# A change to a kernel

A Trainium2 kernel in Tile. Each change is traced through the code before it is run; then its result is given, and at the end why.

## The inputs

From the reference program:

~~~python
D_MODEL = 1024
BATCH = 1
SEQ = 1024
DEPTH = 1
GRID_W = 64
CTX_LEN = 256
DN_HEADS = 4
DN_HEAD_DIM = 128
DN_WIDTH = DN_HEADS * DN_HEAD_DIM
SHORT_CONV = 5
CHUNK = 64
POOL_GROUPS = 4
POOL_WINDOWS = (2, 4, 8, 16)
POOL_WIDTH = D_MODEL - DN_WIDTH
POOL_GROUP_DIM = POOL_WIDTH // POOL_GROUPS
MIX_WIDTH = DN_WIDTH + POOL_WIDTH
D_FF = 128 * ((8 * D_MODEL // 3 + 127) // 128)
FFN_CONV = 3
N_MOD = 6
NORM_EPS = 1e-6
Q_OFF = 0
K_OFF = DN_WIDTH
V_OFF = 2 * DN_WIDTH
Z_OFF = 3 * DN_WIDTH
GATE_OFF = 4 * DN_WIDTH
POOL_OFF = GATE_OFF + 4 * DN_HEADS
IN_COLS = POOL_OFF + POOL_WIDTH
kernel_name = 'hymba_gdn_pool_convffn_dit_block'
_drawn_inputs = setup_inputs
def setup_inputs(seed: int = 0) -> dict:
    key = jax.random.key(seed)
    ks = jax.random.split(key, 21)
    f32 = jnp.float32
    def nrm(k, shape, scale):
        return jax.random.normal(k, shape, f32) * scale
    dt = jnp.exp(jax.random.uniform(ks[13], (DEPTH, 2, DN_HEADS), f32,
                                    minval=math.log(1e-3), maxval=math.log(1e-1)))
    return {
        'x': nrm(ks[0], (BATCH, SEQ, D_MODEL), 1.0),
        'c': nrm(ks[1], (BATCH, D_MODEL), 1.0),
        'ctx': nrm(ks[2], (BATCH, CTX_LEN, D_MODEL), 1.0),
        'c_ctx': nrm(ks[3], (D_MODEL,), 1.0),
        'w_mod': nrm(ks[4], (DEPTH, D_MODEL, N_MOD * D_MODEL), 0.5 * D_MODEL ** -0.5),
        'b_mod': nrm(ks[5], (DEPTH, N_MOD * D_MODEL), 0.02),
        'g_pre_mix': 1.0 + nrm(ks[6], (DEPTH, D_MODEL), 0.05),
        'g_post_mix': 1.0 + nrm(ks[7], (DEPTH, D_MODEL), 0.05),
        'g_pre_ffn': 1.0 + nrm(ks[8], (DEPTH, D_MODEL), 0.05),
        'g_post_ffn': 1.0 + nrm(ks[9], (DEPTH, D_MODEL), 0.05),
        'w_in': nrm(ks[10], (DEPTH, D_MODEL, IN_COLS), D_MODEL ** -0.5),
        'conv_qkv': nrm(ks[11], (DEPTH, SHORT_CONV, 3 * DN_WIDTH), SHORT_CONV ** -0.5),
        'a_log': jnp.log(jax.random.uniform(ks[12], (DEPTH, 2, DN_HEADS), f32, minval=1.0, maxval=16.0)),
        'dt_bias': jnp.log(jnp.expm1(dt)),
        'o_norm': 1.0 + nrm(ks[14], (DEPTH, DN_HEAD_DIM), 0.05),
        'pool_w': nrm(ks[15], (DEPTH, POOL_GROUPS, POOL_GROUP_DIM, POOL_GROUP_DIM), POOL_GROUP_DIM ** -0.5),
        'pool_scale': 1.0 + nrm(ks[16], (DEPTH, POOL_WIDTH), 0.05),
        'w_out': nrm(ks[17], (DEPTH, MIX_WIDTH, D_MODEL), MIX_WIDTH ** -0.5),
        'w_up': nrm(ks[18], (DEPTH, D_MODEL, 2 * D_FF), D_MODEL ** -0.5),
        'conv_ffn': nrm(ks[19], (DEPTH, FFN_CONV, D_FF), FFN_CONV ** -0.5),
        'w_down': nrm(ks[20], (DEPTH, D_FF, D_MODEL), D_FF ** -0.5),
    }
def setup_inputs(seed=0):
    import zlib
    import numpy as np
    out = dict(_drawn_inputs(seed))
    spreads = {}
    factors = {'ctx': 6.143,
     'c_ctx': 8.0,
     'g_pre_mix': 3.021,
     'g_post_mix': 3.736,
     'g_pre_ffn': 3.001,
     'g_post_ffn': 3.801,
     'o_norm': 6.792,
     'pool_scale': 4.34}
    for name, (base, spread) in spreads.items():
        noise = np.random.default_rng([zlib.crc32(name.encode()), seed]).standard_normal(out[name].shape)
        drawn = base * np.exp(spread * noise) if base else spread * noise
        out[name] = jnp.asarray(drawn.astype(out[name].dtype))
    for name, factor in factors.items():
        out[name] = (out[name] * factor).astype(out[name].dtype)
    return out
~~~

## The kernel

This version passes the check below. Parts that the changes do not touch are left out, as marked.

~~~python
from contextlib import ExitStack
import numpy as np
import concourse.bass as bass
import concourse.tile as tile
from concourse import mybir
from concourse._compat import with_exitstack
F32 = mybir.dt.float32
F32R = mybir.dt.float32r
I32 = mybir.dt.int32
AF = mybir.ActivationFunctionType
ALU = mybir.AluOpType
PSUM = bass.MemoryType.PSUM
DRAM = bass.MemoryType.DRAM
P = 128
D = 1024
KT = D // P
T = 1024
NT = T // P
TC = 256
NTC = TC // P
NH = 4
NF = 22
WINDOWS = (2, 4, 8, 16)
GW = 64
GR = T // GW
EPS = 1e-6
# ... lines 27 to 36 left out
def kernel_body(ctx: ExitStack, tc: tile.TileContext, I, out):
    nc = tc.nc
    V, S, G, TE = nc.vector, nc.scalar, nc.gpsimd, nc.tensor
    const = ctx.enter_context(tc.tile_pool(name="const", bufs=1, side="left"))
    dram = ctx.enter_context(tc.tile_pool(name="dram", bufs=1, space=DRAM))
# ... lines 42 to 59 left out
        for _ in range(3):
# ... lines 61 to 65 left out
    blk_i = [dram.tile([2, 4, 8, 32, 32], F32, name=f"blk_i{h}") for h in range(5)]
    blk_x = [dram.tile([2, 4, 8, 32, 32], F32, name=f"blk_x{h}") for h in range(5)]
    blk_t = [dram.tile([2, 4, 8, 32, 32], F32, name=f"blk_t{h}") for h in range(5)]
    qkvd = [[dram.tile([P, T], F32, name=f"qkvd{h}_{i}") for i in range(3)] for h in range(NH)]
    zdram = [dram.tile([P, T], F32, name=f"zdram{h}") for h in range(NH)]
    mixh = [dram.tile([NT, P, P], F32, name=f"mixh{h}") for h in range(NH)]
    mixp = [dram.tile([NT, P, P], F32, name=f"mixp{h}") for h in range(4)]
# ... lines 73 to 77 left out
    a2 = const.tile([P, 8], F32, name="a2")
    ssq = const.tile([P, 16], F32, name="ssq")
# ... lines 80 to 91 stand in the diff
    hctx, dctx, st, st2 = ExitStack(), ExitStack(), ExitStack(), ExitStack()
    hp = hctx.enter_context(tc.tile_pool(name="hT", bufs=1, side="right", reuse_waits="tile"))
    h_hi = hp.tile([P, KT, T], F32R, name="h_hi")
    h_lo = hp.tile([P, KT, T], F32R, name="h_lo")
    wp = hctx.enter_context(tc.tile_pool(name="win", bufs=3, side="right", reuse_waits="tile"))
    da = dctx.enter_context(tc.tile_pool(name="dna", bufs=2, side="left", reuse_waits="tile"))
    cp = st.enter_context(tc.tile_pool(name="hc", bufs=1, side="left", reuse_waits="tile"))
    c_hi = cp.tile([P, KT, TC], F32R, name="c_hi")
    c_lo = cp.tile([P, KT, TC], F32R, name="c_lo")
    gsb = cp.tile([P, TC + T], F32, name="gsb")
    xp = st2.enter_context(tc.tile_pool(name="xload", bufs=1, side="left", reuse_waits="tile"))
# ... lines 103 to 105 left out
        ps = pa([P, 512])
# ... lines 107 to 116 left out
    S.dma_start(out=xc, in_=I["ctx"].rearrange("(t p) d -> p t d", p=P))
    S.dma_start(out=cst, in_=I["consts"])
    S.dma_start(out=gv, in_=I["gatevec"].partition_broadcast(P))
    S.dma_start(out=wg, in_=I["w_gate"])
# ... lines 121 to 123 left out
            w = xp.tile([P, 4, 512], F32, name="w_mod", bufs=3)
# ... lines 125 to 128 left out
    for cg in (2, 3, 0, 1):
# ... lines 130 to 138 left out
            sq = xp.tile([P, D], mybir.dt.bfloat16, name="sq")
# ... lines 140 to 165 left out
    def gate_tables(who, nt, o):
# ... lines 167 to 170 left out
        ps = pb([P, nt, 16])
# ... lines 172 to 180 left out
        S.activation(e, e, AF.Exp, scale=-1.0)
# ... lines 182 to 197 left out
        cum, eg, neg, etg, etot = tl("ncum"), tl("eg"), tl("neg"), tl("etg"), tl("etot")
# ... lines 199 to 210 left out
        gt[who] = dict(beta=beta, ncum=cum, eg=eg, neg=neg, etg=etg, etot=etot, gd=gd)
    S.activation(gv[:, 0, :], gv[:, 0, :], AF.Exp)
    V.tensor_scalar(gv[:, 0, :], gv[:, 0, :], -1.0, None, ALU.mult)
    gate_tables("c", NTC, 0)
# ... lines 215 to 221 stand in the diff
            split(whi, wlo, w)
# ... lines 223 to 254 stand in the diff
            xv = xp.tile([P, D], F32, name="xv", bufs=5)
            nc.sync.dma_start(out=xv, in_=xsrc[t])
            xt.append(xv)
        token_stats(xt[4 * hf:4 * hf + 4], 4 * hf)
        gps = pa([P, 512])
        make_hT(xt[4 * hf:4 * hf + 4], h_hi, h_lo, 512 * hf, 0, gps)
# ... lines 261 to 264 left out
    nt, ng, GT = 8, 2, 4
    dp = dctx.enter_context(tc.tile_pool(name="dn", bufs=1, side="left", reuse_waits="tile"))
    pctx = ExitStack()
    pp = pctx.enter_context(tc.tile_pool(name="dnp", bufs=1, side="right", reuse_waits="tile"))
    Ut = [dp.tile([P, 8, 64], F32, name=f"U{d}") for d in range(2)]
    for d in range(2):
        G.memset(Ut[d], 0.0)
    raws = [pp.tile([P, T + 4], F32, name=f"raw{i}") for i in range(2)]
# ... lines 273 to 275 left out
    rawc = [0]
    state = {}
    def t4(name):
        return pp.tile([P, T], F32, name=name, tag="t4", bufs=3)
    def head_tables(who, h):
        tb = gt[who]
        names = ("beta", "ncum", "eg", "neg", "etg", "etot")
        if who == "c":
            r = {n: tb[n].rearrange("p (d h) t -> p d (h t)", d=2) for n in names}
            r["gd"] = tb["gd"].rearrange("(d h) t -> d (h t)", d=2)
        else:
            r = {n: tb[n].rearrange("p (d h) t -> p d h t", d=2)[:, :, h, :] for n in names}
            r["gd"] = tb["gd"].rearrange("(d h) t -> d h t", d=2)[:, h, :]
        return r
    def dn_tok(kq, vT, tb, hasq):
        sk = dp.tile([P, 8], F32, name="sk", bufs=3)
        sq_ = dp.tile([P, 8], F32, name="sqq", bufs=3) if hasq else None
        ktok, vr = [], []
        for i in range(ng):
            ps = pb([P, GT, P])
            for t in range(GT):
                TE.transpose(ps[:, t, :], kq[:, 0, (i * GT + t) * P:(i * GT + t + 1) * P], ident)
            kt = dp.tile([P, GT, P], F32, name="ktok", bufs=4)
            S.copy(kt, ps)
            for t in range(GT):
# ... lines 301 to 306 stand in the diff
        bp = dp.tile([P, 2, 8], F32, name="bp", bufs=3)
        btg = dp.tile([P, 2, 8], F32, name="btg", bufs=3)
        V.tensor_scalar(ske, sk, EPS, None, ALU.add)
        rsqrt(sr, ske, nt)
        V.tensor_tensor(rc, sr, sr, ALU.mult)
        V.tensor_tensor(sr, sr, ske, ALU.mult)
# ... lines 313 to 326 stand in the diff
                for t in range(GT):
# ... lines 328 to 359 stand in the diff
                                           ALU.mult, ALU.mult)
                for q in range(4):
# ... lines 362 to 368 stand in the diff
        B = pp.tile([P, 32, 32], F32, name="sB")
        X = pp.tile([P, 32, 32], F32, name="sX")
        tmp = pp.tile([P, 256], F32, name="stmp")
        for d in range(2):
            nc.sync.dma_start(out=X[32 * d:32 * d + 32], in_=v[0][d])
# ... lines 374 to 385 stand in the diff
        S.copy(B[:n], X[:n].rearrange("p r c -> p c r"))
# ... lines 387 to 485 stand in the diff
        rs = dp.tile([P, 4], F32, name="ors", bufs=2)
        for i, t in enumerate(tiles):
            jk = dp.tile([P, P], mybir.dt.bfloat16, name="jk", bufs=2)
            S.activation(jk, otiles[t], AF.Square, accum_out=ss[:, i:i + 1])
# ... lines 490 to 496 stand in the diff
        for i, t in enumerate(tiles):
            z = dp.tile([P, P], F32, name="z", bufs=3)
# ... lines 499 to 573 stand in the diff
            dst = rbuf[:, 0:n] if 2 * s < w else m.rearrange("p (r c) -> p r c", c=GW)
            V.tensor_tensor(dst, rbuf[:, 0:n], rbuf[:, s:s + n], ALU.add)
            s *= 2
        for hf in range(2):
            hs = slice(512 * hf, 512 * hf + 512)
            inv = dp.tile([P, 512], F32, name="inv", tag="N", bufs=8)
# ... lines 580 to 584 left out
            split(mh, ml, m[:, hs])
            ps = pb([P, 512])
            for i, (a, b) in enumerate(((pwh, mh), (pwh, ml), (pwl, mh))):
                TE.matmul(ps, lhsT=a, rhs=b, start=(i == 0), stop=(i == 2))
            y = dp.tile([P, 4, P], F32, name="py", tag="A", bufs=4)
            S.activation(y.rearrange("p t c -> p (t c)"), ps, AF.Copy, scale=sm[:, SM_PSC + gi:SM_PSC + gi + 1])
# ... lines 591 to 604 stand in the diff
        V.tensor_tensor(ggc[:, 0], mod[:, 16:24, 0], sm[:, SM_GPOST:SM_GPOST + 8], ALU.mult)
        V.tensor_tensor(ggc[:, 1], mod[:, 40:48, 0], sm[:, SM_GPOSTF:SM_GPOSTF + 8], ALU.mult)
        gp = pb([P, P])
        TE.transpose(gp[:16, :], ggc.rearrange("p a k -> p (a k)"), ident)
        ggs = wp.tile([16, P], F32, name="ggs", tag="w_lo")
# ... lines 610 to 632 stand in the diff
    wop = wo_ctx.enter_context(tc.tile_pool(name="wo", bufs=1, side="right", reuse_waits="tile"))
    wo_hi = wop.tile([P, KT, D], F32R, name="wo_hi")
    wo_lo = wop.tile([P, KT, D], F32R, name="wo_lo")
    yp = wop.tile([P, NT, D], F32, name="yp")
# ... lines 637 to 667 stand in the diff
    h2_hi = h2p.tile([P, KT, T], F32R, name="h2_hi")
    h2_lo = h2p.tile([P, KT, T], F32R, name="h2_lo")
    wf_ctx = ExitStack()
    wf = wf_ctx.enter_context(tc.tile_pool(name="wfin", bufs=1, side="left", reuse_waits="tile"))
# ... lines 672 to 681 left out
        ps = [pa([P, 512]) for _ in range(2)]
# ... lines 683 to 687 left out
        sq = wf.tile([P, D], F32, name="ysq", bufs=1)
        ss = small.tile([P, 1], F32, name="yss")
        rs = small.tile([P, 1], F32, name="yrs")
        S.activation(sq, y, AF.Square, accum_out=ss)
# ... lines 692 to 696 left out
        S.activation(sq, y, AF.Square, accum_out=ss)
# ... lines 698 to 700 left out
        for hf in range(2):
# ... lines 702 to 711 left out
    fp = fctx.enter_context(tc.tile_pool(name="ffn", bufs=2, side="right", reuse_waits="tile"))
# ... lines 713 to 719 left out
    def split_w(src, shape, tag, bufs):
        w = fp.tile(shape, F32, name="f_st", tag="f_st", bufs=3)
        nc.sync.dma_start(out=w, in_=src)
        whi = fp.tile(shape, F32R, name=f"{tag}h", bufs=bufs)
        wlo = fp.tile(shape, F32R, name=f"{tag}l", bufs=bufs)
        split(whi, wlo, w)
        return whi, wlo
    ends = {0: 1}
    f = 1
    while f < NF:
        n = 2 if NF - f != 3 else 3
# ... lines 731 to 750 stand in the diff
        dw[f] = split_w(I["w_down"][f * P:(f + 1) * P, :], [P, D], "wd", 3)
        if f not in ends:
            continue
        fs = range(f - ends[f] + 1, f + 1)
# ... lines 755 to 761 stand in the diff
                        TE.matmul(ps[g], lhsT=a[:, ts], rhs=b[:, 512 * g:512 * g + 512],
                                  start=(ff == fs[0] and i == 0), stop=(ff == fs[-1] and i == 2))
            for g in range(2):
                av = acc[:, t, 512 * g:512 * g + 512]
                if f == 0:
                    S.copy(av, ps[g])
                else:
                    V.tensor_tensor(av, ps[g], av, ALU.add)
            if last:
                x1 = fp.tile([P, D], F32, name="x1", tag="f_st", bufs=3)
                nc.sync.dma_start(out=x1, in_=x1d[t])
                sq = fp.tile([P, D], F32, name="sqo", tag="sg", bufs=2)
# ... lines 774 to 776 left out
                V.tensor_scalar(ss, ss, 1.0 / D, EPS, ALU.mult, ALU.add)
                rsqrt(rs, ss, 1)
                V.scalar_tensor_tensor(sq, acc[:, t, :], rs, gg2, ALU.mult, ALU.mult)
                G.tensor_tensor(sq, sq, x1, ALU.add)
                nc.sync.dma_start(out=out[t * P:(t + 1) * P, :], in_=sq)
    fctx.close()
# ... lines 783 to 788 stand in the diff
    i = np.arange(P)
    c = np.zeros((P, C_N), np.float32)
    c[:, C_ID:C_ID + P] = np.eye(P)
# ... lines 792 to 797 left out
    for g, w in enumerate(WINDOWS):
        left = w // 2
# ... lines 800 to 804 left out
def _lay(inp):
# ... lines 806 to 812 left out
    w_in, w_mod = a["w_in"][0], a["w_mod"][0]
    wg = np.zeros((P, KT, 32), np.float32)
    wg[:, :, :16] = w_in[:, 2048:2064].reshape(KT, P, 16).transpose(1, 0, 2)
    consts, inv = _consts()
    return {
# ... lines 818 to 824 stand in the diff
def kernel(**inputs):
    import concourse.bacc as bacc
    from concourse.bass_utils import run_bass_kernel_spmd
# ... lines 828 to 838 left out
~~~

## The check

Each version is built for the chip and then run in the instruction-level simulator with its race detector on. The run must end, and the outputs must be finite and agree with the reference within bounds. A version can fail by a data race, a semaphore race, a deadlock, NaN or inf, wrong values, a read of memory that it has not written, or a refusal by the build. The simulator fills memory that was never written with NaN and refuses most reads of bytes that still belong to an earlier tile. Tile gives a tile its slot at its first write; tiles of one tag take their slots in the order in which the code first writes them, while other ready work may be reordered; a deadlock over slots is found when the kernel is built.

## Change 1, to the kernel above

~~~diff
--- before.py
+++ after.py
@@ -80,12 +80,15 @@
     rstd = const.tile([P, 16], F32, name="rstd")
     sh1 = mod[:, 0:8, :]
     bm = sm[:, SM_BMOD:SM_BMOD + 48]
-    psA = ctx.enter_context(tc.tile_pool(name="psA", bufs=3, space=PSUM))
-    psB = ctx.enter_context(tc.tile_pool(name="psB", bufs=5, space=PSUM))
+    psA = ctx.enter_context(tc.tile_pool(name="psA", bufs=2, space=PSUM))
+    psB = ctx.enter_context(tc.tile_pool(name="psB", bufs=2, space=PSUM))
+    psC = ctx.enter_context(tc.tile_pool(name="psC", bufs=4, space=PSUM))
     def pa(shape):
         return psA.tile(shape, F32, name="pa", tag="pa")
     def pb(shape):
         return psB.tile(shape, F32, name="pb", tag="pb")
+    def pc(shape):
+        return psC.tile(shape, F32, name="pc", tag="pc")
     def split(dst_hi, dst_lo, src):
         S.copy(dst_hi, src)
         V.tensor_tensor(dst_lo, src, dst_hi.bitcast(F32), ALU.subtract)
@@ -215,7 +218,7 @@
     def load_split(src):
         his, los = [], []
         for j in range(2):
-            w = wp.tile([P, 4, P], F32, name="w_st", bufs=2)
+            w = wp.tile([P, 4, P], F32, name="w_st", bufs=4)
             nc.sync.dma_start(out=w, in_=src[:, 4 * j:4 * j + 4])
             whi = wp.tile([P, 4, P], F32R, name="w_hi")
             wlo = wp.tile([P, 4, P], F32R, name="w_lo")
@@ -223,32 +226,38 @@
             his.append(whi)
             los.append(wlo)
         return his, los
-    def gemm_T(whi, wlo, hi, lo, n):
-        pss = [pa([P, min(512, n)]) for _ in range((n + 511) // 512)]
-        for k in range(KT):
-            for i, (a, b) in enumerate(((whi, hi), (whi, lo), (wlo, hi))):
-                for g, ps in enumerate(pss):
-                    w = ps.shape[1]
-                    TE.matmul(ps, lhsT=(a[k // 4][:, k % 4, :] if isinstance(a, list) else a[:, k, :]),
-                              rhs=b[:, k, g * 512:g * 512 + w],
-                              start=(k == 0 and i == 0), stop=(k == KT - 1 and i == 2))
-        return pss
-    def conv_silu(pss, j, dst, n, rw):
+    def gemm_T(whi, wlo, hi, lo, n, evict, pool=pa):
+        for g in range((n + 511) // 512):
+            w = min(512, n)
+            ps = pool([P, w])
+            gs = slice(g * 512, g * 512 + w)
+            for k in range(KT):
+                a = [x[k // 4][:, k % 4, :] if isinstance(x, list) else x[:, k, :] for x in (whi, wlo)]
+                TE.matmul(ps, lhsT=a[0], rhs=hi[:, k, gs], start=(k == 0), stop=False)
+                TE.matmul(ps, lhsT=a[0], rhs=lo[:, k, gs], start=False, stop=False)
+                TE.matmul(ps, lhsT=a[1], rhs=hi[:, k, gs], start=False, stop=(k == KT - 1))
+                if k % 2 == 1:
+                    yield 2.6 * w / 512
+            evict(g, gs, ps)
+    def conv_silu(j, dst, n, rw):
         cw = sm[:, SM_CONV + 5 * j:SM_CONV + 5 * j + 5]
-        for g, ps in enumerate(pss):
-            S.copy(rw[:, 2 + g * 512:2 + g * 512 + ps.shape[1]], ps)
         S.activation(dst, rw[:, 0:n], AF.Copy, scale=cw[:, 0:1])
         for m in range(1, 5):
             V.scalar_tensor_tensor(dst, rw[:, m:m + n], cw[:, m:m + 1], dst, ALU.mult, ALU.add)
         S.activation(dst, dst, AF.Silu)
+    def to_raw(rw):
+        return lambda g, gs, ps: S.copy(rw[:, 2 + gs.start:2 + gs.stop], ps)
+    def drain(gen):
+        for _ in gen:
+            pass
     kvc = da.tile([P, 2, T], F32, name="kq", tag="kq")
     rawcs = [cp.tile([P, TC + 4], F32, name=f"rawc{i}") for i in range(2)]
     for r in rawcs:
         G.memset(r[:, 0:2], 0.0)
         G.memset(r[:, TC + 2:TC + 4], 0.0)
     for n, j in enumerate(range(4, 12)):
-        pss = gemm_T(*load_split(I["w_in_t"][j]), c_hi, c_lo, TC)
-        conv_silu(pss, j, kvc[:, n // 4, (n % 4) * TC:(n % 4 + 1) * TC], TC, rawcs[n % 2])
+        drain(gemm_T(*load_split(I["w_in_t"][j]), c_hi, c_lo, TC, to_raw(rawcs[n % 2])))
+        conv_silu(j, kvc[:, n // 4, (n % 4) * TC:(n % 4 + 1) * TC], TC, rawcs[n % 2])
     xt = []
     for hf in range(2):
         for t in range(4 * hf, 4 * hf + 4):
@@ -301,6 +310,7 @@
                 jk = dp.tile([P, P], mybir.dt.bfloat16, name="jk", bufs=2)
                 S.activation(jk, kt[:, t, :], AF.Square, accum_out=sk[:, i * GT + t:i * GT + t + 1])
             ktok.append(kt)
+            yield 1.5
         ske = dp.tile([P, 8], F32, name="ske", bufs=2)
         sr = dp.tile([P, 8], F32, name="sr", bufs=2)
         rc = dp.tile([P, 8], F32, name="rc", bufs=2)
@@ -313,14 +323,18 @@
         for d in range(2):
             V.tensor_tensor(bp[:, d, :], tb["beta"][:, d, :], rc, ALU.mult)
             V.tensor_tensor(btg[:, d, :], bp[:, d, :], tb["etg"][:, d, :], ALU.mult)
+        yield 4.0
+        return dict(ktok=ktok, vr=vr, bp=bp, btg=btg, sq=sq_, sr=sr)
+    def dn_vals(kq, vT, tk, hasq):
         for i in range(ng):
             ps = pb([P, GT, P])
             for t in range(GT):
                 TE.transpose(ps[:, t, :], vT[:, (i * GT + t) * P:(i * GT + t + 1) * P], ident)
             vt = dp.tile([P, GT, P], F32, name="vr", bufs=4)
             for t in range(GT):
-                S.activation(vt[:, t, :], ps[:, t, :], AF.Copy, scale=sr[:, i * GT + t:i * GT + t + 1])
-            vr.append(vt)
+                S.activation(vt[:, t, :], ps[:, t, :], AF.Copy, scale=tk["sr"][:, i * GT + t:i * GT + t + 1])
+            tk["vr"].append(vt)
+            yield 1.5
         if hasq:
             for i in range(ng):
                 ps = pb([P, GT, P])
@@ -328,32 +342,33 @@
                     TE.transpose(ps[:, t, :], kq[:, 1, (i * GT + t) * P:(i * GT + t + 1) * P], ident)
                 for t in range(GT):
                     jk = dp.tile([P, P], mybir.dt.bfloat16, name="jk", bufs=2)
-                    S.activation(jk, ps[:, t, :], AF.Square, accum_out=sq_[:, i * GT + t:i * GT + t + 1])
-            V.tensor_scalar(sq_, sq_, P * EPS, P * EPS * EPS, ALU.mult, ALU.add)
-        return dict(ktok=ktok, vr=vr, bp=bp, btg=btg, sq=sq_)
+                    S.activation(jk, ps[:, t, :], AF.Square, accum_out=tk["sq"][:, i * GT + t:i * GT + t + 1])
+                yield 1.0
+            V.tensor_scalar(tk["sq"], tk["sq"], P * EPS, P * EPS * EPS, ALU.mult, ALU.add)
     def decay(tb, d, i):
-        Gb = pool_of_decay[0].tile([P, GT, P], F32, name="Gb", bufs=2)
+        Gb = dp.tile([P, GT, P], F32, name="Gb", bufs=2)
         nc.sync.dma_start(out=Gb, in_=tb["gd"][d, i * GT * P:(i + 1) * GT * P].partition_broadcast(P))
         for t in range(GT):
-            G.tensor_scalar(Gb[:, t, :], Gb[:, t, :], tb["ncum"][:, d, i * GT + t:i * GT + t + 1], 0.0, ALU.add, ALU.min)
+            V.tensor_scalar(Gb[:, t, :], Gb[:, t, :], tb["ncum"][:, d, i * GT + t:i * GT + t + 1], 0.0,
+                            ALU.add, ALU.min)
         S.activation(Gb, Gb, AF.Exp)
         sg = 1 if d == 0 else -1
         G.affine_select(out=Gb, in_=Gb, pattern=[[0, GT], [sg, P]], compare_op=ALU.is_ge, fill=0.0, base=0,
                         channel_multiplier=-sg)
         return Gb
-    pool_of_decay = [dp]
+    def kprod(kq, i, c):
+        ps = pb([P, GT, P])
+        for t in range(GT):
+            ts = slice((i * GT + t) * P, (i * GT + t + 1) * P)
+            TE.matmul(ps[:, t, :], lhsT=kq[:, 0, ts], rhs=kq[:, c, ts], start=True, stop=True)
+        return ps
     def dn_prep(kq, tb, tk, blk):
         Nn = {}
-        for j in range(ng):
+        for i in range(ng):
+            ps = kprod(kq, i, 0)
             for d in range(2):
-                i = j if d == 0 else ng - 1 - j
                 Dt = decay(tb, d, i)
                 N = dp.tile([P, GT, P], F32, name="N", bufs=8)
-                ps = pb([P, GT, P])
-                for t in range(GT):
-                    tt = i * GT + t
-                    TE.matmul(ps[:, t, :], lhsT=kq[:, 0, tt * P:(tt + 1) * P], rhs=kq[:, 0, tt * P:(tt + 1) * P],
-                              start=True, stop=True)
                 for t in range(GT):
                     tt = i * GT + t
                     V.scalar_tensor_tensor(N[:, t, :], ps[:, t, :], tk["bp"][:, d, tt:tt + 1], Dt[:, t, :],
@@ -362,7 +377,19 @@
                     nc.sync.dma_start(out=blk[0][d, q, i * GT:(i + 1) * GT].rearrange("u r c -> r u c"),
                                       in_=N[32 * q:32 * q + 32, :, 32 * q:32 * q + 32])
                 Nn[d, i] = N
+                yield 2.0
         return Nn
+    def dn_attn(kq, tb):
+        Aa = {}
+        for i in range(ng):
+            ps = kprod(kq, i, 1)
+            for d in range(2):
+                Dt = decay(tb, d, i)
+                A = dp.tile([P, GT, P], F32, name="A", bufs=4)
+                V.tensor_tensor(A, ps, Dt, ALU.mult)
+                Aa[d, i] = A
+                yield 2.0
+        return Aa
     def dn_solve(blk):
         n = 64
         v = [x.rearrange("d q u r c -> d (q u) r c") for x in blk]
@@ -374,12 +401,14 @@
         V.tensor_copy(B[0:32], X[0:32].rearrange("p r c -> p c r"))
         S.copy(B[32:64], X[32:64])
         V.tensor_scalar(X[:n], B[:n], -1.0, None, ALU.mult)
+        yield 8.0
         for m in range(1, 31):
             r = 31 - m
             tv = tmp[:n, :r * m].rearrange("p (r c) -> p r c", c=m)
             V.tensor_tensor(tv, bc(B[:n, m + 1:32, m:m + 1], [n, r, m]), bc(X[:n, m:m + 1, 0:m], [n, r, m]),
                             ALU.mult)
             V.tensor_tensor(X[:n, m + 1:32, 0:m], X[:n, m + 1:32, 0:m], tv, ALU.subtract)
+            yield 0.8
         G.affine_select(out=X[:n], in_=X[:n], pattern=[[1, 32], [-1, 32]], compare_op=ALU.is_gt, fill=0.0,
                         base=0, channel_multiplier=0)
         G.memset(X[:n].rearrange("p r c -> p (r c)")[:, 0:1024:33], 1.0)
@@ -387,99 +416,119 @@
         for d in range(2):
             nc.sync.dma_start(out=v[1][d], in_=X[32 * d:32 * d + 32])
             nc.sync.dma_start(out=v[2][d], in_=B[32 * d:32 * d + 32])
-    def dn_double(d, i, N, blk):
-        U = Ut[d][:, i * GT:(i + 1) * GT, :]
-        xs, ts = (blk[2], blk[1]) if d == 0 else (blk[1], blk[2])
-        for q in ((0, 1, 2) if d == 0 else (1, 2, 3)):
-            c = 32 * (q % 2)
-            nc.sync.dma_start(out=U[32 * q:32 * q + 32, :, c:c + 32],
-                              in_=ts[d, q, i * GT:(i + 1) * GT].rearrange("u r c -> r u c"))
-        for q in range(4):
-            nc.sync.dma_start(out=N[32 * q:32 * q + 32, :, 32 * q:32 * q + 32],
-                              in_=xs[d, q, i * GT:(i + 1) * GT].rearrange("u r c -> r u c"))
-        a0, b0 = (0, 32) if d == 0 else (32, 0)
+        yield 5.0
+    def dn_double(gi, Nd, blk):
+        U = [Ut[d][:, gi[d] * GT:(gi[d] + 1) * GT, :] for d in range(2)]
+        for d in range(2):
+            xs, ts = (blk[2], blk[1]) if d == 0 else (blk[1], blk[2])
+            us = slice(gi[d] * GT, (gi[d] + 1) * GT)
+            for q in ((0, 1, 2) if d == 0 else (1, 2, 3)):
+                c = 32 * (q % 2)
+                nc.sync.dma_start(out=U[d][32 * q:32 * q + 32, :, c:c + 32],
+                                  in_=ts[d, q, us].rearrange("u r c -> r u c"))
+            for q in range(4):
+                nc.sync.dma_start(out=Nd[d][32 * q:32 * q + 32, :, 32 * q:32 * q + 32],
+                                  in_=xs[d, q, us].rearrange("u r c -> r u c"))
+        yield 4.0
         W = dp.tile([P, GT, 64], F32, name="W32", tag="W", bufs=2)[:, :, 0:32]
-        wps, tps = pb([P, GT, 32]), pb([P, GT, 32])
-        ua = 0 if d == 0 else 32
-        for pr in range(2):
-            a, b = 64 * pr + a0, 64 * pr + b0
-            for t in range(GT):
-                TE.matmul(wps[b:b + 32, t, :], lhsT=N[a:a + 32, t, b:b + 32], rhs=U[a:a + 32, t, ua:ua + 32],
-                          start=True, stop=True)
-            S.activation(W[b:b + 32], wps[b:b + 32], AF.Copy, scale=-1.0)
-        up = 0 if d == 0 else 1
-        for pr in (up, 1 - up):
-            a, b = 64 * pr + a0, 64 * pr + b0
-            for t in range(GT):
-                if pr == up:
-                    TE.matmul(tps[b:b + 32, t, :], lhsT=N[b:b + 32, t, b:b + 32], rhs=W[b:b + 32, t, :],
+        wps = pb([P, GT, 32])
+        for d in range(2):
+            ua = 32 * d
+            for pr in range(2):
+                a, b = 64 * pr + 32 * d, 64 * pr + 32 - 32 * d
+                for t in range(GT):
+                    TE.matmul(wps[b:b + 32, t, :], lhsT=Nd[d][a:a + 32, t, b:b + 32], rhs=U[d][a:a + 32, t, ua:ua + 32],
                               start=True, stop=True)
-                TE.matmul(tps[a:a + 32, t, :], lhsT=W[b:b + 32, t, :], rhs=N[b:b + 32, t, b:b + 32],
-                          start=True, stop=True)
-            if pr == up:
-                S.copy(U[b:b + 32, :, ua:ua + 32], tps[b:b + 32])
-            V.tensor_copy(N[a:a + 32, :, b:b + 32], tps[a:a + 32])
-        a, b = (0, 64) if d == 0 else (64, 0)
+        S.activation(W, wps, AF.Copy, scale=-1.0)
+        yield 1.5
+        for d in range(2):
+            tps = pb([P, GT, 32])
+            for pr in (d, 1 - d):
+                a, b = 64 * pr + 32 * d, 64 * pr + 32 - 32 * d
+                for t in range(GT):
+                    if pr == d:
+                        TE.matmul(tps[b:b + 32, t, :], lhsT=Nd[d][b:b + 32, t, b:b + 32], rhs=W[b:b + 32, t, :],
+                                  start=True, stop=True)
+                    TE.matmul(tps[a:a + 32, t, :], lhsT=W[b:b + 32, t, :], rhs=Nd[d][b:b + 32, t, b:b + 32],
+                              start=True, stop=True)
+            for pr in (d, 1 - d):
+                a, b = 64 * pr + 32 * d, 64 * pr + 32 - 32 * d
+                if pr == d:
+                    S.copy(U[d][b:b + 32, :, 32 * d:32 * d + 32], tps[b:b + 32])
+                V.tensor_copy(Nd[d][a:a + 32, :, b:b + 32], tps[a:a + 32])
+        yield 2.5
         W2 = dp.tile([P, GT, 64], F32, name="W64", tag="W", bufs=2)
         wps, tps = pb([P, GT, 64]), pb([P, GT, 64])
-        for t in range(GT):
-            TE.matmul(wps[b:b + 64, t, :], lhsT=N[a:a + 64, t, b:b + 64], rhs=U[a:a + 64, t, :], start=True, stop=True)
-        S.activation(W2[b:b + 64], wps[b:b + 64], AF.Copy, scale=-1.0)
-        for t in range(GT):
-            TE.matmul(tps[a:a + 64, t, :], lhsT=W2[b:b + 64, t, :], rhs=N[b:b + 64, t, b:b + 64], start=True, stop=True)
-        V.tensor_copy(N[a:a + 64, :, b:b + 64], tps[a:a + 64])
-    def dn_attn(kq, tb, d, i):
-        Dt = decay(tb, d, i)
-        A = dp.tile([P, GT, P], F32, name="A", bufs=4)
-        ps = pb([P, GT, P])
-        for t in range(GT):
-            tt = i * GT + t
-            TE.matmul(ps[:, t, :], lhsT=kq[:, 0, tt * P:(tt + 1) * P], rhs=kq[:, 1, tt * P:(tt + 1) * P],
-                      start=True, stop=True)
-        V.tensor_tensor(A, ps, Dt, ALU.mult)
-        return A
-    def dn_scan(h, kq, tb, hasq, tk, tt, Tm, Aa, otiles, first):
         for d in range(2):
-            t = tt[d]
+            a, b = 64 * d, 64 - 64 * d
+            for t in range(GT):
+                TE.matmul(wps[b:b + 64, t, :], lhsT=Nd[d][a:a + 64, t, b:b + 64], rhs=U[d][a:a + 64, t, :],
+                          start=True, stop=True)
+        S.activation(W2, wps, AF.Copy, scale=-1.0)
+        yield 1.5
+        for d in range(2):
+            a, b = 64 * d, 64 - 64 * d
+            for t in range(GT):
+                TE.matmul(tps[a:a + 64, t, :], lhsT=W2[b:b + 64, t, :], rhs=Nd[d][b:b + 64, t, b:b + 64],
+                          start=True, stop=True)
+        V.tensor_copy(Nd[0][0:64, :, 64:128], tps[0:64])
+        S.copy(Nd[1][64:128, :, 0:64], tps[64:128])
+        yield 1.5
+    def dn_scan(units, kq, tb, hasq, tk, Nn, Aa, otiles, first):
+        st_ = []
+        for key, d, t in units:
             i, u = t // GT, t % GT
             ts = slice(t * P, (t + 1) * P)
-            S0 = None if first else state[h, d]
+            p1 = pc([P, 2, P])
+            S0 = None if first else state[key, d]
+            if not first:
+                TE.matmul(p1[:, 0, :], lhsT=kq[:, 0, ts], rhs=S0, start=True, stop=True)
+            st_.append((key, d, t, i, u, ts, p1, S0))
+        Xs, p2s = [], []
+        for key, d, t, i, u, ts, p1, S0 in st_:
+            if first:
+                Xs.append(tk["vr"][i][:, u, :])
+            else:
+                X = dp.tile([P, P], F32, name="X", bufs=3)
+                V.scalar_tensor_tensor(X, p1[:, 0, :], tb["neg"][:, d, t:t + 1], tk["vr"][i][:, u, :],
+                                       ALU.mult, ALU.add)
+                Xs.append(X)
+        for x in st_:
+            key, d, t, i, u, ts, p1, S0 = x
+            p2 = pc([P, 3, P])
+            p2s.append(p2)
             if hasq:
-                S1 = dp.tile([P, P], F32, name=f"S{d}", bufs=2)
+                TE.matmul(p2[:, 1, :], lhsT=kq[:, 1, ts], rhs=S0, start=True, stop=True)
+        wss = []
+        for (key, d, t, i, u, ts, p1, S0), X in zip(st_, Xs):
+            TE.matmul(p1[:, 1, :], lhsT=Nn[d, i][:, u, :], rhs=X, start=True, stop=True)
+        for key, d, t, i, u, ts, p1, S0 in st_:
+            ws = dp.tile([P, P], F32, name="ws", bufs=3)
+            S.activation(ws, p1[:, 1, :], AF.Copy, scale=tk["btg"][:, d, t:t + 1])
+            wss.append(ws)
+        for (key, d, t, i, u, ts, p1, S0), ws, p2 in zip(st_, wss, p2s):
+            TE.matmul(p2[:, 0, :], lhsT=tk["ktok"][i][:, u, :], rhs=ws, start=True, stop=True)
+        for (key, d, t, i, u, ts, p1, S0), p2 in zip(st_, p2s):
+            S1 = dp.tile([P, P], F32, name=f"S{d}", bufs=2) if hasq else dp.tile([P, P], F32, name="Sc", bufs=9)
+            state[key, d] = S1
+            if first:
+                V.tensor_copy(S1, p2[:, 0, :])
             else:
-                S1 = dp.tile([P, P], F32, name="Sc", bufs=9)
-            state[h, d] = S1
-            if first:
-                X = tk["vr"][i][:, u, :]
+                V.scalar_tensor_tensor(S1, S0, tb["etot"][:, d, t:t + 1], p2[:, 0, :], ALU.mult, ALU.add)
+        if not hasq:
+            return
+        for (key, d, t, i, u, ts, p1, S0), p2 in zip(st_, p2s):
+            w = dp.tile([P, P], F32, name="wv", bufs=3)
+            S.activation(w, p1[:, 1, :], AF.Copy, scale=tk["bp"][:, d, t:t + 1])
+            TE.matmul(p2[:, 2, :], lhsT=Aa[d, i][:, u, :], rhs=w, start=True, stop=True)
+        for (key, d, t, i, u, ts, p1, S0), p2 in zip(st_, p2s):
+            eg = tb["eg"][:, d, t:t + 1]
+            if t not in otiles:
+                otiles[t] = dp.tile([P, P], F32, name="o", bufs=10)
+                S.activation(otiles[t], p2[:, 1, :], AF.Copy, scale=eg)
             else:
-                ps = pb([P, 2, P])
-                TE.matmul(ps[:, 0, :], lhsT=kq[:, 0, ts], rhs=S0, start=True, stop=True)
-                if hasq:
-                    TE.matmul(ps[:, 1, :], lhsT=kq[:, 1, ts], rhs=S0, start=True, stop=True)
-                X = dp.tile([P, P], F32, name="X", bufs=3)
-                V.scalar_tensor_tensor(X, ps[:, 0, :], tb["neg"][:, d, t:t + 1], tk["vr"][i][:, u, :],
-                                       ALU.mult, ALU.add)
-            wps = pb([P, P])
-            TE.matmul(wps, lhsT=Tm[d][:, u, :], rhs=X, start=True, stop=True)
-            ws = dp.tile([P, P], F32, name="ws", bufs=3)
-            S.activation(ws, wps, AF.Copy, scale=tk["btg"][:, d, t:t + 1])
-            dps = pb([P, 2, P])
-            TE.matmul(dps[:, 0, :], lhsT=tk["ktok"][i][:, u, :], rhs=ws, start=True, stop=True)
-            if first:
-                V.tensor_copy(S1, dps[:, 0, :])
-            else:
-                V.scalar_tensor_tensor(S1, S0, tb["etot"][:, d, t:t + 1], dps[:, 0, :], ALU.mult, ALU.add)
-            if hasq:
-                w = dp.tile([P, P], F32, name="wv", bufs=3)
-                S.activation(w, wps, AF.Copy, scale=tk["bp"][:, d, t:t + 1])
-                TE.matmul(dps[:, 1, :], lhsT=Aa[d][:, u, :], rhs=w, start=True, stop=True)
-                eg = tb["eg"][:, d, t:t + 1]
-                if t not in otiles:
-                    otiles[t] = dp.tile([P, P], F32, name="o", bufs=10)
-                    S.activation(otiles[t], ps[:, 1, :], AF.Copy, scale=eg)
-                else:
-                    V.scalar_tensor_tensor(otiles[t], ps[:, 1, :], eg, otiles[t], ALU.mult, ALU.add)
-                V.tensor_tensor(otiles[t], dps[:, 1, :], otiles[t], ALU.add)
+                V.scalar_tensor_tensor(otiles[t], p2[:, 1, :], eg, otiles[t], ALU.mult, ALU.add)
+            V.tensor_tensor(otiles[t], p2[:, 2, :], otiles[t], ALU.add)
     def dn_out(h, tiles, tk, otiles):
         n = len(tiles)
         ss = dp.tile([P, 4], F32, name="oss", bufs=2)
@@ -490,7 +539,7 @@
         for i, t in enumerate(tiles):
             V.scalar_tensor_tensor(ss[:, i:i + 1], ss[:, i:i + 1], 1.0 / P, tk["sq"][:, t:t + 1], ALU.mult, ALU.add)
         rsqrt(rs, ss, n)
-        ps = pb([P, n, P])
+        ps = pc([P, n, P])
         for i, t in enumerate(tiles):
             S.activation(otiles[t], otiles[t], AF.Copy, scale=rs[:, i:i + 1])
             TE.transpose(ps[:, i, :], otiles[t], ident)
@@ -499,75 +548,127 @@
             nc.sync.dma_start(out=z, in_=zdram[h][:, t * P:(t + 1) * P])
             V.scalar_tensor_tensor(z, ps[:, i, :], sm[:, SM_ONORM:SM_ONORM + 1], z, ALU.mult, ALU.mult)
             nc.sync.dma_start(out=mixh[h][t], in_=z)
-    def dn_prepare(kq, vT, tb, hasq, b):
-        blk = (blk_i[b], blk_x[b], blk_t[b])
-        tk = dn_tok(kq, vT, tb, hasq)
-        Nn = dn_prep(kq, tb, tk, blk)
-        dn_solve(blk)
+    ev = set()
+    def stream_ctx():
+        kq, tb = kvc[:, 0:1, :], head_tables("c", 0)
+        blk = (blk_i[4], blk_x[4], blk_t[4])
+        tk = yield from dn_tok(kq, kvc[:, 1, :], tb, False)
+        Nn = yield from dn_prep(kq, tb, tk, blk)
+        yield from dn_vals(kq, kvc[:, 1, :], tk, False)
+        yield from dn_solve(blk)
         for j in range(ng):
-            for d in range(2):
-                i = j if d == 0 else ng - 1 - j
-                dn_double(d, i, Nn[d, i], blk)
-        return tk, Nn
-    def dn_head(h, kq, tb, tk, Nn):
-        ot = {}
-        for j in range(2):
-            Tm = [Nn[0, j], Nn[1, 1 - j]]
-            Aa = [dn_attn(kq, tb, 0, j), dn_attn(kq, tb, 1, 1 - j)]
-            for s in range(4 * j, 4 * j + 4):
-                dn_scan(h, kq, tb, True, tk, (s, nt - 1 - s), Tm, Aa, ot, False)
+            yield from dn_double((j, j), (Nn[0, j], Nn[1, j]), blk)
+        for hp in range(2):
+            for s in range(2):
+                units = [(hh, d, 2 * hh + (s if d == 0 else 1 - s)) for hh in (2 * hp, 2 * hp + 1) for d in range(2)]
+                for u in (units[:2], units[2:]):
+                    dn_scan(u, kvc, tb, False, tk, Nn, None, None, s == 0)
+                    yield 1.5
+        ev.add("Qc")
+    heads = {}
+    def stream_P():
+        yield from stream_ctx()
+        for h in range(NH):
+            yield f"G{h}"
+            kq = da.tile([P, 2, T], F32, name="kq", tag="kq")
+            vT = t4("vT")
+            nc.sync.dma_start(out=kq[:, 0, :], in_=qkvd[h][0])
+            nc.sync.dma_start(out=vT, in_=qkvd[h][2])
+            nc.sync.dma_start(out=kq[:, 1, :], in_=qkvd[h][1])
+            yield 4.0
+            tb = head_tables("x", h)
+            blk = (blk_i[h], blk_x[h], blk_t[h])
+            tk = yield from dn_tok(kq, vT, tb, True)
+            Nn = yield from dn_prep(kq, tb, tk, blk)
+            yield from dn_vals(kq, vT, tk, True)
+            yield from dn_solve(blk)
+            heads[h] = [kq, tb, tk, Nn]
+            for j in range(ng):
+                yield from dn_double((j, 1 - j), (Nn[0, j], Nn[1, 1 - j]), blk)
+                ev.add(f"P{h}{j}")
+    def stream_Q(hs):
+        for h in hs:
+            yield f"P{h}0"
+            kq, tb, tk, Nn = heads[h]
+            Aa = yield from dn_attn(kq, tb)
+            ot = {}
+            for s in range(8):
+                if s == 4:
+                    yield f"P{h}1"
+                dn_scan([(h, 0, s), (h, 1, 7 - s)], kq, tb, True, tk, Nn, Aa, ot, False)
+                yield 2.6
                 if s == 5:
+                    yield f"Z{h}"
                     dn_out(h, (3, 4, 2, 5), tk, ot)
-        dn_out(h, (1, 6, 0, 7), tk, ot)
-    def gemm_head(h):
-        for c, j in ((0, 4 + h), (2, 8 + h), (1, h)):
-            pss = gemm_T(*load_split(I["w_in_t"][j]), h_hi, h_lo, T)
-            dst = t4("cv")
-            conv_silu(pss, j, dst, T, raws[rawc[0] % 2])
-            rawc[0] += 1
-            nc.sync.dma_start(out=qkvd[h][c], in_=dst)
-        pss = gemm_T(*load_split(I["w_in_t"][12 + h]), h_hi, h_lo, T)
-        zt = t4("zt")
-        for g, ps in enumerate(pss):
-            S.activation(zt[:, 512 * g:512 * g + 512], ps, AF.Silu)
-        nc.sync.dma_start(out=zdram[h], in_=zt)
-    def prepare_head(h):
-        kq = da.tile([P, 2, T], F32, name="kq", tag="kq")
-        vT = t4("vT")
-        nc.sync.dma_start(out=kq[:, 0, :], in_=qkvd[h][0])
-        nc.sync.dma_start(out=vT, in_=qkvd[h][2])
-        nc.sync.dma_start(out=kq[:, 1, :], in_=qkvd[h][1])
-        tb = head_tables("x", h)
-        tk, Nn = dn_prepare(kq, vT, tb, True, h)
-        return h, kq, tb, tk, Nn
+                    yield 1.0
+            dn_out(h, (1, 6, 0, 7), tk, ot)
+            yield 1.0
+            ev.add(f"Q{h}")
+    def gemm_cols(h, what):
+        for c in what:
+            j = {0: 4, 2: 8, 1: 0, 3: 12}[c] + h
+            w = load_split(I["w_in_t"][j])
+            if c < 3:
+                rw = raws[rawc[0] % 2]
+                rawc[0] += 1
+                yield from gemm_T(*w, h_hi, h_lo, T, to_raw(rw))
+                dst = t4("cv")
+                conv_silu(j, dst, T, rw)
+                nc.sync.dma_start(out=qkvd[h][c], in_=dst)
+            else:
+                zt = t4("zt")
+                yield from gemm_T(*w, h_hi, h_lo, T, lambda g, gs, ps: S.activation(zt[:, gs], ps, AF.Silu))
+                nc.sync.dma_start(out=zdram[h], in_=zt)
+                ev.add(f"Z{h}")
+    def run_streams(gens):
+        now = {g: 0.0 for g in gens}
+        wait = {}
+        while now:
+            ready = [g for g in now if wait.get(g) is None or wait[g] in ev]
+            g = min(ready, key=lambda x: now[x])
+            if wait.get(g):
+                wait[g] = None
+                now[g] = max(now[g], clock[0])
+            try:
+                r = next(g)
+            except StopIteration:
+                del now[g]
+                continue
+            if isinstance(r, str):
+                wait[g] = r
+            else:
+                now[g] += r
+            clock[0] = max(clock[0], min(now.values()))
+    clock = [0.0]
     def pool_group(gi):
         w = WINDOWS[gi]
-        pw = dp.tile([P, P], F32, name="pw", tag="jk2", bufs=1)
-        pwh = dp.tile([P, P], F32R, name="pwh")
-        pwl = dp.tile([P, P], F32R, name="pwl")
+        pw = dp.tile([P, P], F32, name="pw", tag="X", bufs=3)
+        pwh = dp.tile([P, P], F32R, name="pwh", tag="X", bufs=3)
+        pwl = dp.tile([P, P], F32R, name="pwl", tag="X", bufs=3)
         nc.sync.dma_start(out=pw, in_=I["pool_w"][gi])
         split(pwh, pwl, pw)
         left, wd = w // 2, GW + w - 1
         hr = GR + w - 1
-        pss = gemm_T(*load_split(I["w_in_t"][16 + gi]), h_hi, h_lo, T)
+        w_ = load_split(I["w_in_t"][16 + gi])
         u, m = t4("u"), t4("m")
         rbuf = da.tile([P, hr, GW], F32, name="rbuf", tag="kq")
         G.memset(rbuf[:, 0:left], 0.0)
         if hr - left - GR:
             G.memset(rbuf[:, left + GR:hr], 0.0)
-        for hf in range(2):
-            S.copy(u[:, 512 * hf:512 * hf + 512], pss[hf])
+        def cols(hf, gs, ps):
+            S.copy(u[:, gs], ps)
             cbuf = dp.tile([P, GR // 2, wd], F32, name="cbuf", tag="A", bufs=4)
             G.memset(cbuf[:, :, 0:left], 0.0)
             if w - 1 - left:
                 G.memset(cbuf[:, :, left + GW:wd], 0.0)
-            S.copy(cbuf[:, :, left:left + GW], pss[hf].rearrange("p (r c) -> p r c", c=GW))
+            S.copy(cbuf[:, :, left:left + GW], ps.rearrange("p (r c) -> p r c", c=GW))
             s, n = 1, wd
             while s < w:
                 n -= s
                 dst = cbuf[:, :, 0:n] if 2 * s < w else rbuf[:, left + 8 * hf:left + 8 * hf + 8]
                 V.tensor_tensor(dst, cbuf[:, :, 0:n], cbuf[:, :, s:s + n], ALU.add)
                 s *= 2
+        yield from gemm_T(*w_, h_hi, h_lo, T, cols)
         s, n = 1, hr
         while s < w:
             n -= s
@@ -591,14 +692,15 @@
             nc.sync.dma_start(out=mixp[gi][4 * hf:4 * hf + 4].rearrange("t p c -> p t c"), in_=y)
     def mod_rest():
         def load(cg, k):
-            w = wp.tile([P, 512], F32, name="w_m2", tag="w_st", bufs=2)
-            nc.sync.dma_start(out=w, in_=I["wmod2"][k * P:(k + 1) * P, cg * 512:(cg + 1) * 512])
+            w = wp.tile([P, 512], F32, name="w_m2", tag="w_st", bufs=4)
+            nc.sync.dma_start(out=w, in_=I["wmod2"][cg, :, k, :])
             return w
         m2 = wp.tile([P, 32, 2], F32, name="m2", bufs=1)
         for cg in range(8):
             mp = pb([P, 4, 2])
             mod_cols(cg, load, mp, wp, "w_hi")
             V.tensor_copy(m2[:, 4 * cg:4 * cg + 4, :], mp)
+            yield 5.0
         V.tensor_tensor(mod[:, 16:48, 0], m2[:, :, 0], bm[:, 16:48], ALU.add)
         V.scalar_tensor_tensor(a2, mod[:, 32:40, 0], 1.0, sm[:, SM_GPREF:SM_GPREF + 8], ALU.add, ALU.mult)
         ggc = wp.tile([P, 2, 8], F32, name="ggc", bufs=1)
@@ -610,23 +712,23 @@
         S.copy(ggs, gp[:16, :])
         nc.sync.dma_start(out=ggd.rearrange("a k p -> (a k) p"), in_=ggs)
     sh2 = mod[:, 24:32, 0]
-    tbc = head_tables("c", 0)
-    tkc, Nc = dn_prepare(kvc[:, 0:1, :], kvc[:, 1, :], tbc, False, 4)
-    for gi in range(4):
-        pool_group(gi)
-    heads = []
-    for h in range(NH):
-        gemm_head(h)
-        if h == 1:
-            mod_rest()
-        heads.append(prepare_head(h))
-        if h == 0:
-            for s in range(2):
-                for hh in range(NH):
-                    Tm = [Nc[0, hh // 2], Nc[1, hh // 2]]
-                    dn_scan(hh, kvc, tbc, False, tkc, (2 * hh + s, 2 * hh + 1 - s), Tm, None, None, s == 0)
-        else:
-            dn_head(*heads[h - 1])
+    def stream_G():
+        for gi in range(4):
+            yield from pool_group(gi)
+        yield from gemm_cols(0, (0, 2, 1))
+        ev.add("G0")
+        yield from gemm_cols(1, (0, 2, 1))
+        ev.add("G1")
+        yield from gemm_cols(0, (3,))
+        yield from gemm_cols(2, (0, 2, 1))
+        ev.add("G2")
+        yield from gemm_cols(1, (3,))
+        yield from gemm_cols(3, (0, 2, 1))
+        ev.add("G3")
+        yield from gemm_cols(2, (3,))
+        yield from mod_rest()
+        yield from gemm_cols(3, (3,))
+    run_streams([stream_G(), stream_P(), stream_Q((0, 1, 2))])
     pctx.close()
     hctx.close()
     wo_ctx = ExitStack()
@@ -637,31 +739,33 @@
     wst = wo_ctx.enter_context(tc.tile_pool(name="wost", bufs=1, side="right", reuse_waits="tile"))
     order = (3, 4, 2, 5, 1, 6, 0, 7)
     ks = (4, 5, 6, 7, 0, 1, 2, 3)
-    for k in ks:
-        for g in range(2):
-            gs = slice(512 * g, 512 * g + 512)
-            w = wst.tile([P, 512], F32, name="wo_st", bufs=2)
-            nc.sync.dma_start(out=w, in_=I["w_out"][k * P:(k + 1) * P, gs])
-            split(wo_hi[:, k, gs], wo_lo[:, k, gs], w)
     def wo_mm(ps, k, a, b, first, last):
         for i, (x, y) in enumerate(((a, wo_hi), (b, wo_hi), (a, wo_lo))):
             for g in range(2):
                 TE.matmul(ps[g], lhsT=x, rhs=y[:, k, 512 * g:512 * g + 512], start=(first and i == 0),
                           stop=(last and i == 2))
-    for t in order:
-        mx = wst.tile([P, 7, P], F32, name="mx", bufs=1)
-        for n, k in enumerate(ks[:7]):
-            src = mixp[k - 4] if k >= 4 else mixh[k]
-            nc.sync.dma_start(out=mx[:, n, :], in_=src[t])
-        mxh = wst.tile([P, 7, P], F32R, name="mxh", bufs=1)
-        mxl = wst.tile([P, 7, P], F32R, name="mxl", bufs=1)
-        split(mxh, mxl, mx)
-        ps = [pa([P, 512]) for _ in range(2)]
-        for n, k in enumerate(ks[:7]):
-            wo_mm(ps, k, mxh[:, n, :], mxl[:, n, :], n == 0, n == 6)
-        for g in range(2):
-            S.copy(yp[:, t, 512 * g:512 * g + 512], ps[g])
-    dn_head(*heads[3])
+    def stream_wo():
+        for k in ks:
+            for g in range(2):
+                gs = slice(512 * g, 512 * g + 512)
+                w = wst.tile([P, 512], F32, name="wo_st", bufs=2)
+                nc.sync.dma_start(out=w, in_=I["w_out"][k * P:(k + 1) * P, gs])
+                split(wo_hi[:, k, gs], wo_lo[:, k, gs], w)
+        for t in order:
+            mx = wst.tile([P, 7, P], F32, name="mx", bufs=1)
+            for n, k in enumerate(ks[:7]):
+                src = mixp[k - 4] if k >= 4 else mixh[k]
+                nc.sync.dma_start(out=mx[:, n, :], in_=src[t])
+            mxh = wst.tile([P, 7, P], F32R, name="mxh", bufs=1)
+            mxl = wst.tile([P, 7, P], F32R, name="mxl", bufs=1)
+            split(mxh, mxl, mx)
+            ps = [pa([P, 512]) for _ in range(2)]
+            for n, k in enumerate(ks[:7]):
+                wo_mm(ps, k, mxh[:, n, :], mxl[:, n, :], n == 0, n == 6)
+                yield 2.0
+            for g in range(2):
+                S.copy(yp[:, t, 512 * g:512 * g + 512], ps[g])
+    run_streams([stream_wo(), stream_Q((3,))])
     dctx.close()
     fctx = ExitStack()
     h2p = fctx.enter_context(tc.tile_pool(name="h2", bufs=1, side="left", reuse_waits="tile"))
@@ -731,20 +835,23 @@
         ends[f + n - 1] = n
         f += n
     gh, gl, dw = {}, {}, {}
+    fu = pc
+    nfd = [0]
+    def fd(shape):
+        nfd[0] += 1
+        return (pa if nfd[0] % 2 else pb)(shape)
     for f in range(NF):
-        pss = gemm_T(*split_w(I["w_up_t"][f], [P, KT, P], "wu", 3), h2_hi, h2_lo, T)
         rw = graw[f % 2]
-        for g, ps in enumerate(pss):
-            S.copy(rw[:, 1 + 512 * g:513 + 512 * g], ps)
+        drain(gemm_T(*split_w(I["w_up_t"][f], [P, KT, P], "wu", 3), h2_hi, h2_lo, T,
+                     lambda g, gs, ps: S.copy(rw[:, 1 + gs.start:1 + gs.stop], ps), fu))
         cw = sm[:, SM_FCONV + 3 * f:SM_FCONV + 3 * f + 3]
         sg = fp.tile([P, T], F32, name="sg", bufs=2)
         V.tensor_scalar(sg, rw[:, 0:T], cw[:, 0:1], None, ALU.mult)
         V.scalar_tensor_tensor(sg, rw[:, 1:T + 1], cw[:, 1:2], sg, ALU.mult, ALU.add)
         V.scalar_tensor_tensor(sg, rw[:, 2:T + 2], cw[:, 2:3], sg, ALU.mult, ALU.add)
         S.activation(sg, sg, AF.Silu)
-        pss = gemm_T(*split_w(I["w_up_t"][NF + f], [P, KT, P], "wu", 3), h2_hi, h2_lo, T)
-        for g, ps in enumerate(pss):
-            V.tensor_tensor(sg[:, 512 * g:512 * g + 512], ps, sg[:, 512 * g:512 * g + 512], ALU.mult)
+        drain(gemm_T(*split_w(I["w_up_t"][NF + f], [P, KT, P], "wu", 3), h2_hi, h2_lo, T,
+                     lambda g, gs, ps: V.tensor_tensor(sg[:, gs], ps, sg[:, gs], ALU.mult), fu))
         gh[f] = fp.tile([P, T], F32R, name="gh", bufs=3)
         gl[f] = fp.tile([P, T], F32R, name="gl", bufs=3)
         split(gh[f], gl[f], sg)
@@ -755,7 +862,7 @@
         last = f == NF - 1
         for t in range(NT):
             ts = slice(t * P, (t + 1) * P)
-            ps = [pb([P, 512]) for _ in range(2)]
+            ps = [fd([P, 512]) for _ in range(2)]
             for ff in fs:
                 for i, (a, b) in enumerate(((gh[ff], dw[ff][0]), (gh[ff], dw[ff][1]), (gl[ff], dw[ff][0]))):
                     for g in range(2):
@@ -783,6 +890,8 @@
 def _tiles(w):
     n = w.shape[1] // P
     return np.ascontiguousarray(w.reshape(w.shape[0] // P, P, n, P).transpose(2, 1, 0, 3))
+def _rows(w):
+    return np.ascontiguousarray(w.reshape(w.shape[0] // P, P, -1, 512).transpose(2, 1, 0, 3))
 def _cols(v):
     return np.ascontiguousarray(v.reshape(-1, P).T)
 def _consts():
@@ -818,7 +927,7 @@
         "x": a["x"][0], "ctx": a["ctx"][0], "smalls": np.ascontiguousarray(smalls), "consts": consts,
         "invcount": inv,
         "gatevec": np.ascontiguousarray(np.stack([a["a_log"][0].reshape(8), a["dt_bias"][0].reshape(8)])),
-        "wmod1": w_mod[:, :2048].reshape(KT, P, 4, 512).transpose(2, 1, 0, 3), "wmod2": np.ascontiguousarray(w_mod[:, 2048:]),
+        "wmod1": _rows(w_mod[:, :2048]), "wmod2": _rows(w_mod[:, 2048:]),
         "w_in_t": np.concatenate([_tiles(w_in[:, :2048]), _tiles(w_in[:, 2064:])]), "w_gate": wg,
         "pool_w": a["pool_w"][0], "w_out": a["w_out"][0], "w_up_t": _tiles(a["w_up"][0]), "w_down": a["w_down"][0],
     }
~~~

### Trace

1. Hunks in order.
 - PSUM becomes psA 2, psB 2, psC 4.
 - `w_st` goes from 2 to 4 slots.
 - `gemm_T` becomes a generator, one bank per 512 columns, with an `evict` callback. `conv_silu` loses its copies.
 - `dn_tok` is split, giving `dn_vals`. `decay` moves an op from GpSimd to Vector. `kprod` is shared by both directions. `dn_attn` makes all four A tiles.
 - `dn_double` handles both directions at once.
 - `dn_scan` takes two units with p1/p2 from psC. `dn_out` uses psC.
 - Streams and `run_streams` replace the plain loops. Pool weights use tag X.
 - wmod2 is relaid through `_rows`. The wo phase runs as a stream beside head 3. The FFN uses psC for the up product and alternates psA/psB for the down product.

2. PSUM size: 2+2+4 = 8 banks. The largest tiles are [P,4,128] and [P,512] fp32 at 2048 B, and p2 at 1536 B. Each fits one bank.

3. `gemm_T`, n=1024. For g=0, k=0 has start=True and k=7's third matmul has stop=True; g=1 repeats this in another bank. `to_raw` writes 2:514, then 514:1026. For n=256, w=256 and it writes 2:258. `conv_silu` runs after both evictions. The lambdas over `rw`, `zt` and `sg` run before those names are rebound.

4. `dn_double`, 32 level. `S.activation(W, wps, ...)` reads all 128 partitions. Are all written? d=0 writes b=32 and 96; d=1 writes b=0 and 64. All four quadrants are covered. Row tiles 0, 64, 32, 96 feed quadrants 1, 3, 0, 2, so no quadrant has two row tiles. The Trainium skill measures that collision per bank and quadrant.
 For tps, d=0: quadrants 1 and 0 come from rows 32-63, quadrant 2 from rows 96-127. Reads are b=32, a=0 and a=64, all written. d=1: quadrants 2, 3 and 1 are written and read.

5. 64 level: d=0 writes 64:128 from rows 0:64, and d=1 writes 0:64 from rows 64:128. The full W2 copy is therefore initialised. tps gets 0:64 and 64:128. U is filled at q 0,1,2 or 1,2,3, and the S.copy target matches the old (32, cols 0:32) and (64, cols 32:64).

6. `dn_scan`: p1[:,0] is read into X before p1[:,1] is written, since X is that matmul's rhs. p2[:,1], then [:,0], then [:,2] each use start=True. Does a later start spoil earlier data? The Trainium skill's PSUM page says that only bits are cleared, not data, and nothing accumulates here. Two units take p1a, p1b, p2a, p2b: exactly four slots. p1 frees after the `wv` read, p2 after the o additions, and neither needs a fifth bank.

7. Sc, 9 slots: 4 finals from hp=0, 4 first states of hp=1, one spare. S1a takes the spare, its op frees S0a, and S1b takes that. This closes.
 Context chunks: t = 2hh+s or 2hh+1-s, and t//4 = hh//2, which matches the old Nc index.

8. Stream order is the serious suspicion: can P for head h+2 sit ahead of Q(h) on shared tags (kq 2, N 8, Gb 2, jk 2, pb 2)? If P(h+2) waited for kq(h) while its pb, Gb or jk came before those of Q(h), the build would deadlock.
 Costs: a column tile in G is 2·4·2.6 = 20.8. Pools end at 83.2, G0 at 145.6, G1 208, Z0 228.8, G2 291.2, Z1 312, G3 374.4, Z2 395.2.
 P: the context part takes 7+8+3+37+22+12 = 89. A head reaches its first double's end at 72 (4+7+8+5+37+11) and its second at 83.

9. Clock: `min(now.values())` includes the waiting Q at 0, so `clock` stays low and P resumes at 89, not 145.6. Does P overrun? P00 comes at 161, P01 at 172. Q, with the smallest time, runs at once up to s=5, then waits for Z0. At G1, P resumes at 172 for head 1. This needs the slots of kvc or a rbuf, and the context scans are already issued. At Z0 (228.8) Q emits all the rest of head 0. Only at G2 (291.2) does P start head 2, needing kq0, N0, vr0 and ktok0, whose last readers are all emitted. P10 244, P11 255, Z1 312 finish Q(1) before P(3) at 374.4. P20 327, P21 338, Z2 395.2 finish Q(2). No P(h+2) work precedes Q(h).

10. `kprod` holds a pb bank over a yield. Another stream may take the second and ask for a third. The holder's next work is `decay` plus a V op, needing Gb and N (in `dn_attn`, Gb and A). Gb is used before the next yield, so it is never kept while a stream is switched out. The bank drains.
 Tag X: pool 3 holds up to three until its final matmuls (83.2), while context scans begin near 77. Those pool matmuls need pb banks of context work already issued, not X. No cycle.
 Tag A: cbuf and py end before G0, hence before Q's first A. Lines 580-584 (mh, ml) are left out.

11. `dn_vals` reads `tk["sr"]`, written in `dn_tok`; sq is filled before `heads[h]` is set. `zdram[h]` is read after event Z{h}. In the second run P30, P31 and Z3 are in `ev`. `stream_Q` uses no tile of pp, hp or wp, so closing pctx and hctx takes nothing from it.

12. wmod2: `_rows` gives [8,128,8,512], and `[cg, :, k, :]` is [128,512] with columns cg·512. wmod1 uses the same transpose as before.

13. Operands: the Vector `tensor_scalar` on Gb is SBUF with fp32 pointer scalars. V ops on p1/p2 have one PSUM input. No GpSimd op touches PSUM. Bank sharing between S.copy and V.tensor_copy is ordered by Tile.

14. Space: `w_st` adds 4 KiB, while jk2, pwh and pwl give back 1.5 KiB. The total cannot be formed because const is partly left out.

15. FFN: `fd` alternates pa and pb, one each per token tile, with two slots in each pool. The up product's two banks come from psC's four.

16. Early phase: `gps` holds one pa while `make_hT` runs. Its PSUM use is left out, so the smaller pools cannot be confirmed there.

17. No fault follows from the printed lines. The riskiest new access is P's reuse of the kq/Gb/jk/pb tags beside Q. The `yield f"G{h}"` waits close it, since G2 comes after Z0 and G3 after Z1. The forecast is a pass, with remaining doubt on hidden PSUM use and space.

Verdict before the run: it passes the check (chance of passing: 77 in 100).

### Result

The version passed the check.

## Why change 1 passed

A near version produced NaN or inf:

~~~text
NonfiniteError: zdram0_96 has 16384 nan elements, 100%
~~~

From that version to this one:

~~~diff
--- before.py
+++ after.py
@@ -432,5 +432,5 @@
         yield 4.0
         W = dp.tile([P, GT, 64], F32, name="W32", tag="W", bufs=2)[:, :, 0:32]
-        wps, tps = pb([P, GT, 32]), pb([P, 2, GT, 32])
+        wps = pb([P, GT, 32])
         for d in range(2):
             ua = 32 * d
@@ -443,18 +443,18 @@
         yield 1.5
         for d in range(2):
-            for pr in range(2):
+            tps = pb([P, GT, 32])
+            for pr in (d, 1 - d):
                 a, b = 64 * pr + 32 * d, 64 * pr + 32 - 32 * d
                 for t in range(GT):
                     if pr == d:
-                        TE.matmul(tps[b:b + 32, d, t, :], lhsT=Nd[d][b:b + 32, t, b:b + 32], rhs=W[b:b + 32, t, :],
+                        TE.matmul(tps[b:b + 32, t, :], lhsT=Nd[d][b:b + 32, t, b:b + 32], rhs=W[b:b + 32, t, :],
                                   start=True, stop=True)
-                    TE.matmul(tps[a:a + 32, d, t, :], lhsT=W[b:b + 32, t, :], rhs=Nd[d][b:b + 32, t, b:b + 32],
+                    TE.matmul(tps[a:a + 32, t, :], lhsT=W[b:b + 32, t, :], rhs=Nd[d][b:b + 32, t, b:b + 32],
                               start=True, stop=True)
-        for d in range(2):
-            for pr in range(2):
+            for pr in (d, 1 - d):
                 a, b = 64 * pr + 32 * d, 64 * pr + 32 - 32 * d
                 if pr == d:
-                    S.copy(U[d][b:b + 32, :, 32 * d:32 * d + 32], tps[b:b + 32, d])
-                V.tensor_copy(Nd[d][a:a + 32, :, b:b + 32], tps[a:a + 32, d])
+                    S.copy(U[d][b:b + 32, :, 32 * d:32 * d + 32], tps[b:b + 32])
+                V.tensor_copy(Nd[d][a:a + 32, :, b:b + 32], tps[a:a + 32])
         yield 2.5
         W2 = dp.tile([P, GT, 64], F32, name="W64", tag="W", bufs=2)
@@ -599,4 +599,5 @@
                 yield 2.6
                 if s == 5:
+                    yield f"Z{h}"
                     dn_out(h, (3, 4, 2, 5), tk, ot)
                     yield 1.0
@@ -619,4 +620,5 @@
                 yield from gemm_T(*w, h_hi, h_lo, T, lambda g, gs, ps: S.activation(zt[:, gs], ps, AF.Silu))
                 nc.sync.dma_start(out=zdram[h], in_=zt)
+                ev.add(f"Z{h}")
     def run_streams(gens):
         now = {g: 0.0 for g in gens}
~~~

The change emits head 0's output in `stream_Q` and its z columns in `stream_G`, and `run_streams` fixes their order. The weakest place is `dn_out(h, (3, 4, 2, 5), tk, ot)`, which loads `zdram[h]` in [128,128] pieces.

By the yield costs, `P01` is added at 172, but the z columns of head 0 end only at 228.8. Q's own time is then 23.6, the smallest, so without a wait it would emit those loads first. Tile derives dependencies from the order in which accesses are emitted, so a load emitted before any write of that DRAM tile has nothing to wait for.

The near version has neither `yield f"Z{h}"` nor `ev.add(f"Z{h}")`. Its message, 16384 NaN elements, 100%, in `zdram0_96`, fits one 128 × 128 load of head 0's never-written z, since the simulator fills such memory with NaN. Which load it was is likely the first, t = 3; the message names no instruction. The other difference, one `tps` bank per direction in `dn_double`, touches no access of `zdram`, so it neither makes nor removes this fault.

Here the event is added after `nc.sync.dma_start(out=zdram[h], in_=zt)` is emitted, and Q passes its wait only then. The real load-after-store order comes from Tile's tracking of that pair. The deciding rule comes from the code (emission order) and the stated NaN fill.

The trace in hindsight. The forecast was right. Step 11 decided it: "`zdram[h]` is read after event Z{h}". Step 9 also has Q reach its Z0 wait after P01 (172) and leave it at 228.8, but the trace did not say that without the wait the z loads would be emitted before the store.

Step 9's "runs at once up to s=5" holds only from P01 on: after s=3 the line `if s == 4` makes Q wait for `P{h}1`, reached at 172, eleven units after P00, and the step leaves that stop out. The recounted costs hold.

Step 17 ranked slot reuse as riskiest; the near failure was the z read. Steps 10, 14 and 16 leaned on left-out lines or an unformed total; the pass settles their slot, space and early PSUM doubts for the build and simulator only. No chip run is shown.

To carry over. When straight-line kernel code is split into interleaved generators, find for every DRAM tile which stream emits its write and which its first read, and, where these are different streams of the same `run_streams` call, check that an event added after the write's emission gates the read.
